# A change to a kernel

A Trainium2 kernel in Tile. Each change is traced through the code before it is run; then its result is given, and at the end why.

## The inputs

From the reference program:

~~~python
D_MODEL = 1024
BATCH = 1
SEQ = 1024
DEPTH = 2
CHUNK = 64
N_EVEN = (DEPTH + 1) // 2
N_ODD = DEPTH // 2
EPS = 1e-6
S5_WIDTH = D_MODEL
S5_GROUP = 16
S5_GROUPS = S5_WIDTH // S5_GROUP
S5_STATE = 64
RET_HEADS = 8
RET_DK = D_MODEL // (2 * RET_HEADS)
RET_DV = D_MODEL // RET_HEADS
RET_QK = RET_HEADS * RET_DK
RET_WIDTH = RET_HEADS * RET_DV
ROPE_BASE = 10000.0
AB_IN = 2 * S5_WIDTH + 2 * RET_QK + 2 * RET_WIDTH
AB_MIX = S5_WIDTH + RET_WIDTH
CONV_WIDTH = D_MODEL
CONV_K = 31
C_IN = 3 * CONV_WIDTH
kernel_name = 'hybrid_s5_retention_conformer_conv'
_drawn_inputs = setup_inputs
def setup_inputs(seed: int = 0) -> dict:
    key = jax.random.key(seed)
    ks = jax.random.split(key, 24)
    f32 = jnp.float32
    nrm = lambda k, shape, s: jax.random.normal(k, shape, f32) * s
    G, N, H = S5_GROUPS, S5_STATE, S5_GROUP
    a_re = -0.5 + nrm(ks[4], (N_EVEN, G, N), 0.01)
    a_im = math.pi * jnp.arange(N, dtype=f32)[None, None, :] + nrm(ks[5], (N_EVEN, G, N), 0.01)
    log_dt = jax.random.uniform(ks[6], (N_EVEN, G), f32, math.log(1e-3), math.log(1e-1))
    return {
        'x': nrm(ks[0], (BATCH, SEQ, D_MODEL), 1.0),
        'norm_g': 1.0 + nrm(ks[1], (DEPTH, D_MODEL), 0.01),
        'final_g': 1.0 + nrm(ks[2], (D_MODEL,), 0.01),
        'w_in_ab': nrm(ks[3], (N_EVEN, D_MODEL, AB_IN), D_MODEL ** -0.5),
        's5_a_re': a_re,
        's5_a_im': a_im,
        's5_log_dt': log_dt,
        's5_b_re': nrm(ks[7], (N_EVEN, G, N, H), (2.0 * H) ** -0.5),
        's5_b_im': nrm(ks[8], (N_EVEN, G, N, H), (2.0 * H) ** -0.5),
        's5_c_re': nrm(ks[9], (N_EVEN, G, H, N), (2.0 * N) ** -0.5),
        's5_c_im': nrm(ks[10], (N_EVEN, G, H, N), (2.0 * N) ** -0.5),
        's5_d': nrm(ks[11], (N_EVEN, S5_WIDTH), 1.0),
        's5_glu_w': nrm(ks[12], (N_EVEN, S5_WIDTH, S5_WIDTH), S5_WIDTH ** -0.5),
        's5_glu_b': nrm(ks[13], (N_EVEN, S5_WIDTH), 0.01),
        'w_out_ab': nrm(ks[14], (N_EVEN, AB_MIX, D_MODEL), AB_MIX ** -0.5),
        'w_in_c': nrm(ks[15], (N_ODD, D_MODEL, C_IN), D_MODEL ** -0.5),
        'conv_w': nrm(ks[16], (N_ODD, CONV_K, CONV_WIDTH), CONV_K ** -0.5),
        'conv_b': nrm(ks[17], (N_ODD, CONV_WIDTH), 0.01),
        'conv_ln_g': 1.0 + nrm(ks[18], (N_ODD, CONV_WIDTH), 0.01),
        'conv_ln_b': nrm(ks[19], (N_ODD, CONV_WIDTH), 0.01),
        'w_out_c': nrm(ks[20], (N_ODD, CONV_WIDTH, D_MODEL), CONV_WIDTH ** -0.5),
    }
def setup_inputs(seed=0):
    import zlib
    import numpy as np
    out = dict(_drawn_inputs(seed))
    spreads = {}
    factors = {'norm_g': 5.542,
     'final_g': 30.85,
     's5_a_re': 64.0,
     's5_a_im': 50.504,
     's5_log_dt': 51.168,
     's5_b_re': 64.0,
     's5_b_im': 64.0,
     's5_c_re': 64.0,
     's5_c_im': 64.0,
     's5_glu_b': 8.0,
     'conv_b': 8.0,
     'conv_ln_g': 49.534,
     'conv_ln_b': 47.93}
    for name, (base, spread) in spreads.items():
        noise = np.random.default_rng([zlib.crc32(name.encode()), seed]).standard_normal(out[name].shape)
        drawn = base * np.exp(spread * noise) if base else spread * noise
        out[name] = __import__('jax').numpy.asarray(drawn.astype(out[name].dtype))
    for name, factor in factors.items():
        out[name] = (out[name] * factor).astype(out[name].dtype)
    return out
~~~

## The kernel

This version passes the check below. Parts that the changes do not touch are left out, as marked.

~~~python
import math
from contextlib import ExitStack, nullcontext, contextmanager
from itertools import chain
import numpy as np
import concourse.bass as bass
import concourse.tile as tile
from concourse import mybir
from concourse.masks import make_identity
F32 = mybir.dt.float32
F32R = mybir.dt.float32r
I32 = mybir.dt.int32
AF = mybir.ActivationFunctionType
# ... lines 13 to 15 left out
P = 128
D = 1024
T = 1024
KB = 8
HALF = 512
NH = 8
EPS = 1e-6
CONV_K = 31
MAGIC = 12582912.0
N0, HOLD = 4, 2
WARM = 14
# ... lines 27 to 33 stand in the diff
LANES = 2
ORDER = (
# ... lines 36 to 48 left out
    ('SP', ('t_d', 2), ('wf_k1', 0)),
    ('Pool', ('cs2_1', 0), ('te7_1_0', 1)),
    ('Pool', ('s2q0_0', 1), ('cq_1', 5)),
    ('PE', ('mm_oc0_1_0', 6), ('mm_oc1_1_0', 8)),
# ... lines 53 to 70 stand in the diff
    ('Activation', ('gu2_1', 0), ('rs_7_0', 0)),
# ... lines 72 to 78 stand in the diff
    ('DVE', ('ysl1_0', 0), ('gu2_3', 0)),
    ('DVE', ('ysl3_0', 0), ('gu2_2', 0)),
)
def s5_order():
    seq = []
# ... lines 84 to 99 left out
def mv(ap):
    return ap.rearrange("p (a c) -> p c a", a=LANES)
def un(ap):
    return ap.rearrange("p (c a) -> p a c", a=LANES)
def nat(ap):
    return ap.rearrange("p (a c) -> p a c", a=LANES)
V_NG0, V_NG1, V_FG, V_GLUB, V_CB, V_LNG, V_LNB = range(7)
class Halves:
    def __init__(self, tiles):
        self.tiles = [t[:].rearrange("p (k n) -> p k n", k=KB // 2) for t in tiles]
    def __getitem__(self, i):
        p, kb, n = i
        return self.tiles[kb // (KB // 2)][p, kb % (KB // 2), n]
class Trunk:
    TAPS = (5, 5)
    def __init__(self, ctx, tc, A, out, dbg=None):
        self.ctx, self.tc, self.nc, self.A, self.out = ctx, tc, tc.nc, A, out
        self.dbg = dbg or {}
    def pool(self, name, bufs=1, space=None, stack=None, side=None):
        kw = {"space": space} if space is not None else {}
        if side is not None:
            kw["side"] = side
        if space is not DRAM:
            kw["reuse_waits"] = "tile"
        return (stack or self.ctx).enter_context(self.tc.tile_pool(name=name, bufs=bufs, **kw))
    def bank(self, name, aux=True):
        p = self.ps_aux if aux else self.ps_mm
        return p.tile([P, HALF], F32, name=name, tag="aux" if aux else "mm")
    def vec(self, which, kb):
        return self.vecs[:, which * KB + kb: which * KB + kb + 1]
    def plan(self):
# ... lines 131 to 145 stand in the diff
        seq += [(q, f"glu{i}") for i, q in enumerate(glu)]
        def wo(h):
            return [q for nb in range(8) for q in ((A["w_out"][nb], f"wos{nb}_{h}"),
                                                   (A["w_out"][8 + nb], f"wor{nb}_{h}"))]
# ... lines 150 to 160 left out
    def wnext(self, name, ahead=2):
        assert self.wseq[self.wgot][1] == name, (self.wseq[self.wgot][1], name)
        for i in range(self.wgot, min(self.wgot + ahead + 1, len(self.wseq))):
            if i not in self.wissued:
                self.wissued[i] = self.wload(*self.wseq[i])
        self.wgot += 1
        return self.wissued.pop(self.wgot - 1)
    def wahead(self, n):
        for i in range(self.wgot, self.wgot + n):
            if i not in self.wissued:
                self.wissued[i] = self.wload(*self.wseq[i])
# ... lines 172 to 175 left out
        tiles = None
        for tiles in self.wload_pieces(src, name, [D], [self.nc.vector if name[:2] in LO_V or name[:3] in LO_V else self.nc.gpsimd]):
# ... lines 178 to 184 left out
        wf = self.wp.tile([P, D], F32, name=f"wf_{name}", tag="wf", bufs=3)
        wh = self.wp.tile([P, KB, P], F32R, name=f"wh_{name}", tag="wh", bufs=3)
# ... lines 187 to 190 left out
            tiles = [self.op_tile(self.opA, "A1", f"wl{i}_{name}") for i in range(2)]
# ... lines 192 to 194 left out
        wl = self.wp.tile([P, KB, P], F32R, name=f"wl_{name}", tag="wl", bufs=3)
# ... lines 196 to 200 left out
        wf = self.wp.tile([P, D], F32, name=f"wf_{name}", tag="wf", bufs=3)
        wh = self.wp.tile([P, KB, P], F32R, name=f"wh_{name}", tag="wh", bufs=3)
        wl = self.wp.tile([P, KB, P], F32R, name=f"wl_{name}", tag="wl", bufs=3)
# ... lines 204 to 212 left out
    def mm3(self, ps, w, kb, x, start, stop, more=False):
        nc = self.nc
        wh, wl = w
        xh, xl = x
        xh, xl = mv(xh), mv(xl)
# ... lines 218 to 221 left out
    def gemm(self, ps, w, xs, hold=None):
        seq = [(w, xs, kb) for kb in range(KB)]
        self.gemm_seq(ps, seq, hold)
    def gemm_seq(self, ps, seq, hold=None):
# ... lines 226 to 230 left out
    def op_tile(self, pool, tag, name):
        return pool.tile([P, HALF], F32R, name=name, tag=tag)
    def run(self):
        tc, nc, A = self.tc, self.nc, self.A
        self.ps_mm = self.pool("ps_mm", 3, PSUM)
        self.cp = self.pool("cp")
        self.wp = self.pool("wp")
        self.opA = self.pool("opA", 16)
        self.dram = self.pool("dram", 1, DRAM)
        self.ident = self.cp.tile([P, P], F32, name="ident")
        make_identity(nc, self.ident)
        self.ones = self.cp.tile([P, P], F32, name="ones")
# ... lines 243 to 255 left out
        self.gs_d = dt("gs_d", [D, T])
        self.gr_d = dt("gr_d", [D, T])
        self.yn_d = dt("yn_d", [D, T])
# ... lines 259 to 264 stand in the diff
                self.layer0_front(st)
            with ExitStack() as st:
                self.ps_aux = self.pool("ps_aux", 5, PSUM, stack=st)
                self.retention(st)
        with ExitStack() as st:
            self.layer0_back_and_layer1(st)
        self.order(s5_order() + list(ORDER))
    def order(self, pairs):
# ... lines 273 to 279 left out
            key = i.engine.name, t.tensor.name.rsplit("_", 1)[0]
            n = seen[key] = seen.get(key, -1) + 1
            byname[(*key, n)] = i
        for engine, late, early in pairs:
            self.tc.add_manual_dep(byname[(engine, *late)], byname[(engine, *early)].name, mybir.DependencyInfo(
                mybir.DependencyClass.NoSync, mybir.DependencyReason.DATA), reason="order")
    def layer0_front(self, st):
        tc, nc, A = self.tc, self.nc, self.A
        sp = self.pool("s5c", 1, stack=st)
        uv = self.pool("uv", 1, stack=st)
        early, aux = ExitStack(), ExitStack()
        self.ps_aux = self.pool("ps_aux0", 5, PSUM, stack=aux)
        ev = self.pool("ev", 1, stack=early)
        xs = [[None] * KB for _ in range(2)]
# ... lines 294 to 308 left out
        for _ in range(WARM):
            nc.tensor.matmul(idle[:, :P], self.ones[:], self.ones[:], start=True, stop=True)
        acc = [self.bank(f"ss{h}") for h in range(2)]
        wp = [self.wload_pieces(*self.wseq[0], [256, 768], [nc.vector, nc.vector]),
              self.wload_pieces(*self.wseq[1], [D], [nc.gpsimd])]
        w2 = [next(w) for w in wp]
        self.wgot = 2
        xhs = []
        for kb in range(KB):
# ... lines 318 to 336 left out
        for kb in range(KB):
            with self.tc.issue_after(split.ins), self.tc.issue_after(xhs[min(2 * kb + 5, 2 * KB - 1)].ins):
                squares(kb)
        self.xs = xs
        u01 = [[self.bank(f"mm_u{nb}_{h}", aux=nb == 1 or h == 1) for h in range(2)] for nb in range(2)]
        for kb in range(KB):
# ... lines 343 to 350 left out
        self.Rtok = self.mid.tile([P, 8], F32, name="Rtok")
# ... lines 352 to 365 left out
        for kb in range(1, KB):
# ... lines 367 to 374 left out
        def u_block(nb):
            ut = uv.tile([P, 8, P], F32, name=f"ut_{nb}", tag="ut", bufs=2)
            def evac(h, ps):
                r = self.R[:, h * HALF:(h + 1) * HALF]
                o = ut[:, ::-1, h * 64:(h + 1) * 64].rearrange("p j (a m) -> p j a m", a=LANES)
                with self.tc.issue_after(self.u_evac[0].ins) if nb == 1 else nullcontext():
                    self.u_evac[nb] = nc.vector.tensor_tensor(
                        o, ps[:].rearrange("p (m j a) -> p j a m", j=8, a=LANES),
                        r.rearrange("p (a m j) -> p j a m", j=8, a=LANES), op=ALU.mult)
# ... lines 384 to 389 left out
        def gate_block(nb, w, dst):
            gt = uv.tile([P, T], F32, name=f"gt_{nb}", tag="ut", bufs=2)
            def evac(h, ps):
                c = slice(h * HALF, (h + 1) * HALF)
                nc.vector.tensor_tensor(nat(gt[:, c]), un(ps[:]), nat(self.R[:, c]), op=ALU.mult)
                nc.scalar.activation(gt[:, c], gt[:, c], AF.Silu)
            scaled(nb, w, f"g{nb}", evac)
            k = nb % 8
            nc.scalar.dma_start(dst[k * P:(k + 1) * P], gt[:])
        for nb in range(3):
            u_block(nb)
        with self.tc.issue_after(xdma.ins), self.tc.issue_after(r_diag.ins):
            zero = ev.tile([P, P], F32, name="zero")
# ... lines 403 to 408 stand in the diff
        u_block(4)
        self.s5_turned(ev)
        early.close()
        self.s5 = self.pool("s5w", 1, stack=st)
        self.s5_first = self.s5_load(0)
        for nb in range(5, 8):
            u_block(nb)
# ... lines 416 to 421 stand in the diff
                self.s5_states(B)
                if B:
# ... lines 424 to 435 stand in the diff
                       bufs=1 if nb == 0 else 3)
        self.squared = nc.scalar.activation(sq[:], t[:], AF.Square)
        if nb == 0:
            accs[(key, h)] = [sq[:]]
        elif nb < KB - 1:
# ... lines 441 to 445 left out
    def chained(self, made, last=None):
        for ins in made:
            if last is not None:
                self.tc.add_manual_dep(ins.ins, last.ins.name, mybir.DependencyInfo(
                    mybir.DependencyClass.NoSync, mybir.DependencyReason.DATA), reason="chained")
            last = ins
        return last
# ... lines 453 to 465 left out
    def rsqrt(self, dst, src, scale=1.0, pool=False):
# ... lines 467 to 474 left out
    def spread_split(self, ps, r4, pool, name, slots=(("dg", 1), ("sq", 1)), low_scalar=False):
        v, nb = self.nc.vector, r4.shape[1]
        parts = pool.tile([P, 2, nb], F32R, name=f"{name}_hl", tag="hl", bufs=2)
# ... lines 478 to 491 left out
    def spread(self, ps, r4, pool, name, tag="dg", bufs=1, more=()):
# ... lines 493 to 500 left out
    def wide_rsqrt(self, ps, pool, name, scale=1.0, table=None):
        nc, v = self.nc, self.nc.vector
        y, half = (pool.tile([P, HALF], F32, name=f"{name}_{tag}", tag=tag, bufs=1) for tag in ("dg", "sq"))
# ... lines 504 to 514 left out
        ps = self.bank(f"{name}_R")
# ... lines 516 to 518 left out
    def rstd(self, parts, pool, name, idle=0):
# ... lines 520 to 522 left out
        ps = self.bank(f"{name}_ps", aux=not idle)
        self.token_sums([(ps, a) for a in parts])
        if idle:
            wait = self.bank(f"{name}_wait", aux=False)
            with self.tc.issue_after(self.last_stat.ins):
                for _ in range(idle):
                    self.last_idle = nc.tensor.matmul(wait[:, :P], self.ones[:], self.ones[:], start=True, stop=True)
        r4 = pool.tile([P, 4], F32, name=f"{name}_r4", tag="r4", bufs=2)[:, :nb]
        self.rsqrt(r4, ps[:, 0:64 * nb].rearrange("p (b x) -> p b x", x=64)[:, :, 0], 1.0 / D)
        rp = self.bank(f"{name}_R", aux=not idle)
# ... lines 533 to 538 left out
        return rp
    def s5_params(self, sp, tp):
        nc, A = self.nc, self.A
        v = nc.vector
        n_ = [0]
        NP = 32
# ... lines 545 to 551 stand in the diff
            if s2 is None:
                v.tensor_scalar(o[:], a, s1, None, op0=op0)
# ... lines 554 to 557 left out
            return eng.tensor_tensor(o, a, b, op=op)
        def load(name, shape, pool=sp):
# ... lines 560 to 566 stand in the diff
        self.bd = [sp.tile([P, NP, 32], F32, name=f"s5_bd{c}") for c in "ri"]
# ... lines 568 to 574 stand in the diff
            ts(x, x_ap, -87.33, ALU.max, 88.37, ALU.min)
            k = t()
# ... lines 577 to 593 left out
        live = t()
# ... lines 595 to 643 left out
        def cmul(orr, oi, ar, ai, brr, bii, shape, eng=v):
# ... lines 645 to 662 left out
        self.r8 = t(keep="s5_r8")
# ... lines 664 to 717 left out
        x2 = [tp.tile([P, 2, NP, 16], F32, name=f"s5bb{i}", tag="sq", bufs=2) for i in range(2)]
        x1 = [x2[i // 2][:, i % 2] for i in range(4)]
        gp = nc.gpsimd
# ... lines 721 to 723 left out
        tt(x1[3], br[:], bc(cfi), ALU.mult, gp)
        tt(self.bb[0][:], x1[0], x1[1], ALU.subtract, gp)
        tt(self.bb[1][:], x1[2], x1[3], ALU.add, gp)
    def big(self, name, tag, bufs):
        return self.s5.tile([P, 4, P], F32, name=name, tag=tag, bufs=bufs)
    def outer(self, B, o_r, o_i, ar, ai, br, bi, view, op_r=ALU.subtract, op_i=ALU.add):
# ... lines 730 to 736 stand in the diff
    def s5_bank(self, tag, B):
        return self.ps_s5.tile([P, HALF], F32, name=f"{tag}_{B}", tag=tag)
    def s5_turned(self, pool):
        nc = self.nc
        self.pt_d = self.dram.tile([2, 2, P, P], F32, name="pt_d")
        ps = self.bank("turn")
        for c in range(2):
# ... lines 744 to 750 stand in the diff
            for g in range(2):
                r = slice(64 * g, 64 * g + 64)
                with self.tc.issue_after(copied.ins):
                    nc.scalar.copy(q[r, :, 16 * g:16 * g + 16], t[r])
# ... lines 755 to 769 left out
        for bank, t in ((pr, ptr), (pi, pti)):
# ... lines 771 to 779 left out
    def s5_tables(self, B):
        nc, w = self.nc, self.s5
        gp, v = nc.gpsimd, nc.vector
# ... lines 783 to 787 left out
        vt = lambda ap: ap.rearrange("p q (a b) -> p q a b", b=16)
        ea = lambda t: t[:, 0:8, qs].rearrange("p a q -> p q a").unsqueeze(3).broadcast_to([P, 4, 8, 16])
        eb = lambda t: t[:, 0:16, qs].rearrange("p b q -> p q b").unsqueeze(2).broadcast_to([P, 4, 8, 16])
        made = [self.outer(B, Tc[:], Ts[:], ea(self.e2[0]), ea(self.e2[1]), eb(self.e1[0]), eb(self.e1[1]), vt)]
        W3 = w.tile([P, 2, 4, 9 * 16], F32, name=f"W3_{B}", tag="W3", bufs=2)
        made.append(self.outer(B, W3[:, 0], W3[:, 1], pj(self.pr), pj(self.pi), bj(self.cr), bj(self.nci), vm,
                           ALU.add, ALU.subtract))
# ... lines 795 to 801 stand in the diff
        with self.tc.issue_after(self.pt_load.ins) if B == 1 else nullcontext():
            self.u_load = self.nc.sync.dma_start(U[:], self.u_d[B].rearrange("j h g m -> (j h) g m"))
        return U
    def s5_states(self, B):
        nc, w = self.nc, self.s5
        gp, v = nc.gpsimd, nc.vector
        q0 = 4 * B
        W3, Tc, Ts, R8, W2 = self.s5_tab.pop(B)
        U = self.s5_load(B) if B else self.s5_first
        V = []
        for c in range(2):
            ps = self.s5_bank(f"v{c}", B)
            for q in range(4):
                for g2 in range(2):
                    r = slice(64 * g2, 64 * g2 + 64)
                    last_v = nc.tensor.matmul(ps[r, q * P:(q + 1) * P], W2[c][:, q, r], U[:, 2 * q + g2, :],
# ... lines 818 to 831 left out
    def s5_scan(self, B):
        nc, w = self.nc, self.s5
        v = nc.vector
        U, W3, V, Tc, Ts, R8, kp, Kg = self.s5_open.pop(B)
        kd = self.k_d[B]
        self.s5_turn = self.y_last
        for g in range(8):
            nc.sync.dma_start(bass.AP(tensor=kd.tensor, offset=kd.offset + 112 * P + 16 * g,
# ... lines 840 to 846 stand in the diff
        t2, t4 = (fl(self.big(f"m{i}_{B}", "tmpV", 4)) for i in range(2))
        v.tensor_tensor(t2, vi, ts, op=ALU.mult)
        v.tensor_tensor(t4, vr, ts, op=ALU.mult)
        v.tensor_tensor(vr, vr, tc, op=ALU.mult)
        v.tensor_tensor(vi, vi, tc, op=ALU.mult)
        v.tensor_tensor(vr, vr, t2, op=ALU.add)
        v.tensor_tensor(vi, vi, t4, op=ALU.subtract)
        for z in (vr, vi):
            v.tensor_tensor_scan(z, fl(R8), z, 0.0, op0=ALU.mult, op1=ALU.add)
        S = w.tile([P, 2, 4, P], F32, name=f"S_{B}", tag="S", bufs=1)
# ... lines 857 to 859 left out
        t2, t3 = (self.big(f"d{i}_{B}", "tmpV", 4) for i in range(2))
        v.tensor_tensor(c0(t2), c0(zi), c0(Ts), op=ALU.mult)
        v.tensor_tensor(c0(t3), c0(zr), c0(Ts), op=ALU.mult)
# ... lines 863 to 868 left out
    def s5_local(self, B):
        U, Wd, W3, S = self.s5_back[B]
# ... lines 871 to 874 left out
    def s5_out(self, B):
# ... lines 876 to 878 left out
        ps = [self.s5_bank(f"y{g2}", B) for g2 in range(2)]
# ... lines 880 to 891 left out
        last = self.chained(products(), self.kp_last if B < 7 else None)
        if B < 7:
            self.y_last = last
        for g2 in range(2):
# ... lines 896 to 901 stand in the diff
        for i, cb in enumerate((k, k + 4)):
# ... lines 903 to 911 stand in the diff
        (b11, b12), (b21, b22) = ((y[:, :HALF], y[:, HALF:]) for y in yns)
        v = nc.vector
        yield
        with self.tc.issue_after(self.last_raw.ins):
            v.tensor_tensor(b22, b22, b12, op=ALU.subtract)
            v.tensor_tensor(b12, b12, b11, op=ALU.subtract)
# ... lines 918 to 921 left out
            hi = rp.tile([P, T], F32R, name=f"th{i}_{k}", tag="yp", bufs=1)
# ... lines 923 to 926 left out
    def glu_sums(self, g, tag):
# ... lines 928 to 934 left out
        with self.tc.issue_after(self.last_raw.ins):
            v.tensor_tensor(a22, a21, a22, op=ALU.add)
            v.tensor_tensor(a21, a11, a21, op=ALU.subtract)
            v.tensor_tensor(a11, a22, a11, op=ALU.subtract)
            v.tensor_tensor(a12, a12, a11, op=ALU.subtract)
        with self.tc.issue_after(self.last_swap.ins):
            for i in range(2):
                nc.sync.dma_start(self.ws_d[i, m, :, :, c].rearrange("p j k n -> p j (k n)"), q[i])
# ... lines 943 to 966 stand in the diff
                    nc.scalar.preload_act_table_set("gelu_apprx_tanh_and_others")
                parts = self.y_pass(rq, pair)
# ... lines 969 to 977 left out
            def turned():
# ... lines 979 to 982 left out
            if pair < 3:
                with self.tc.issue_after((self.ons[0] if pair in (1,) else self.masked[1]).ins):
                    if pair == 0:
                        self.glu_sums(2, "swp")
                    else:
                        next(parts, None)
    def ret_proj(self, pair):
# ... lines 990 to 997 stand in the diff
        def project(nm):
            w = self.wnext(f"{nm}{pair}")
            raw = raws[nm] = self.rq.tile([P, T], F32, name=f"{nm}raw_{pair}", tag="raw", bufs=2)
            for h in range(2):
                c = slice(h * HALF, (h + 1) * HALF)
                ps = self.bank(f"mm_{nm}{pair}_{h}", aux=False)
# ... lines 1004 to 1006 left out
        def turn(nm, behind=None):
            raw, tab = raws[nm], tabs[nm]
            swp = self.rq.tile([P, T], F32, name=f"{nm}swp_{pair}", tag="swp", bufs=2)
# ... lines 1010 to 1013 left out
            cs = [slice(h * HALF, (h + 1) * HALF) for h in range(2)]
# ... lines 1015 to 1022 left out
        last = project("q")
# ... lines 1024 to 1027 left out
        if pair % 2 == 0:
            for add in qadds:
# ... lines 1030 to 1081 stand in the diff
            ps = self.bank(f"ktp{hf}_{pair}")
# ... lines 1083 to 1091 stand in the diff
        turned()
        S = rp.tile([P, 8, P], F32, name=f"S_{pair}", tag="S", bufs=1)
        for hf in range(2):
            ps = self.bank(f"kv{hf}_{pair}")
# ... lines 1096 to 1115 left out
        for hf in range(2):
# ... lines 1117 to 1129 left out
        for hh in range(2):
# ... lines 1131 to 1134 left out
        todo = []
        for hf in range(2):
# ... lines 1137 to 1161 left out
                on = rp.tile([P, 4, P], F32, name=f"on_{h}_{hf}", tag="on", bufs=3)
# ... lines 1163 to 1174 left out
        for hh in range(2):
# ... lines 1176 to 1181 left out
    def layer0_back_and_layer1(self, st):
        nc, A = self.nc, self.A
        v, gp = nc.vector, nc.gpsimd
        lp = self.lp
        opB = self.pool("opB", 16, stack=st)
        self.ps_aux = self.pool("ps_aux1", 1, PSUM, stack=st)
# ... lines 1188 to 1195 left out
                        f2 = self.wp.tile([P, 2, HALF], F32, name=f"{name}f{i}", tag="wf", bufs=3)
                    f = f2[:, i % 2, :]
                else:
                    f = lp.tile([P, HALF], F32, name=f"{name}f{i}", tag="tp", bufs=3)[:]
                nc.sync.dma_start(f, part)
                a, b = (self.op_tile(self.opA, f"A{h}", f"{name}{q}{i}") for q in "hl")
# ... lines 1202 to 1206 left out
        B = lambda j, h: [self.yn_d[rows(4 * j + k), hs(h)] for k in range(4)]
# ... lines 1208 to 1210 left out
                ops = [self.op_tile(self.opA, f"A{h}", f"{name}{q}{k}") for q in "hl"]
# ... lines 1212 to 1215 left out
        b11, b21 = load_split(B(0, 0), "y11", 0, True), load_split(B(1, 0), "y21", 0, True, self.last_kt)
# ... lines 1217 to 1221 left out
        def product(ps, w, a, x, more=False):
            for k in range(4):
                self.mm3(ps[:], w, 4 * a + k, (x[k][0][:], x[k][1][:]), k == 0 and not more, k == 3, more)
        def spare(name, n):
            return ps_cv.tile([P, HALF], F32, name=name, tag=("cv", "cn")[n % 2])
        held, zs_ = [], {}
        def gated(nb, h, z, turned=False):
# ... lines 1229 to 1244 left out
                a, b = (self.op_tile(opB, f"B{h}", f"ys{q}{nb}_{h}") for q in "hl")
# ... lines 1246 to 1265 left out
        t4 = load_sum("yt4", 1, 0, 0)
        for i, x in ((6, t2), (7, t3), (4, t4)):
            for m in range(2):
# ... lines 1269 to 1273 left out
                for a in range(2):
# ... lines 1275 to 1281 left out
                    else:
                        total = v.tensor_tensor((u2 if i == 6 else u3)[n][:], u2[n][:], ps[:], op=ALU.add)
# ... lines 1284 to 1331 left out
                a, b = (self.op_tile(self.opA, f"A{h}", f"h1{q}{kb}_{h}") for q in "hl")
# ... lines 1333 to 1385 left out
                    s0 = lp.tile([P, HALF], F32, name=f"tp{nb}_{h}_0", tag="tp", bufs=3)
# ... lines 1387 to 1389 left out
                        sk = lp.tile([P, HALF], F32, name=f"tp{nb}_{h}_{k}", tag="tp", bufs=3)
# ... lines 1391 to 1403 left out
                    e0 = lp.tile([P, HALF], F32, name=f"te{nb}_{h}_0", tag="tp", bufs=3)
                    nc.scalar.mul(e0[:], u[:, NT[h]:NT[h] + HALF], cw[:, nb, NT[h]:NT[h] + 1])
                    for k in range(NT[h] + 1, NT[h] + more):
                        ek = lp.tile([P, HALF], F32, name=f"te{nb}_{h}_{k}", tag="tp", bufs=3)
# ... lines 1408 to 1431 left out
            sm = lp.tile([P, HALF], F32, name=f"cs_{h}", tag="cs", bufs=1)
# ... lines 1433 to 1441 left out
        def csquare(h, nb, bank=None):
            sq = bank or (self.opA.tile([P, HALF], F32, name=f"cvq{nb}_{h}", tag="A1") if h else
                  lp.tile([P, HALF], F32, name=f"cvq{nb}_{h}", tag="sq", bufs=1))
# ... lines 1445 to 1455 left out
            sm = lp.tile([P, HALF], F32, name=f"cs2_{h}", tag="cs", bufs=1)
# ... lines 1457 to 1631 left out
        for h in range(2):
# ... lines 1633 to 1668 left out
            with self.at(430000):
# ... lines 1670 to 1676 left out
                sums, spread = self.last_stat, self.last_spread
# ... lines 1678 to 1688 left out
def _shape_constants():
    f = np.float32
    c = {}
    half = 32
# ... lines 1693 to 1697 left out
    gam = 1.0 - 2.0 ** (-5.0 - np.arange(NH, dtype=np.float64))
    i = np.arange(P, dtype=np.float64)
    qd = 0.125 * gam[:, None] ** ((np.arange(T) % P)[None, :] + 1.0)
    qdec = np.repeat(qd.reshape(4, 2, 1, T), 64, axis=2).reshape(4, P, 1, T)
    c["rope_q"] = (rope[None] * qdec).astype(f)
    jj, ii = np.meshgrid(i, i, indexing="ij")
# ... lines 1704 to 1714 stand in the diff
    f = np.float32
    A = {}
    A["xT"] = inp["x"][0].T.reshape(KB, P, T)
    w = inp["w_in_ab"][0]
    s5p = np.arange(D).reshape(8, 8, 16).transpose(0, 2, 1).reshape(D)
    order = np.concatenate([w[:, 0:1024][:, s5p], w[:, 1024:2048][:, s5p], w[:, 4096:5120], w[:, 2048:3072]],
# ... lines 1721 to 1729 stand in the diff
    A["w_out"] = np.concatenate([_blocks(wo[:1024][s5p]), _blocks(wo[1024:])], 0)
    A["w_c"] = _blocks(inp["w_in_c"][0])
    A["w_out_c"] = _blocks(inp["w_out_c"][0])
    col = lambda v: v.reshape(KB, P).T
    A["vecs"] = np.concatenate([col(inp["norm_g"][0]), col(inp["norm_g"][1]), col(inp["final_g"]),
# ... lines 1735 to 1766 left out
~~~

## The check

Each version is built for the chip and then run in the instruction-level simulator with its race detector on. The run must end, and the outputs must be finite and agree with the reference within bounds. A version can fail by a data race, a semaphore race, a deadlock, NaN or inf, wrong values, a read of memory that it has not written, or a refusal by the build. The simulator fills memory that was never written with NaN and refuses most reads of bytes that still belong to an earlier tile. Tile gives a tile its slot at its first write; tiles of one tag take their slots in the order in which the code first writes them, while other ready work may be reordered; a deadlock over slots is found when the kernel is built.

## Change 1, to the kernel above

~~~diff
--- before.py
+++ after.py
@@ -27,7 +27,7 @@
 RMM = 5
 IDLE = 4
 TWICE = ("wo", "cb", "ca", "cg")
-LO_V = {f"g{i}" for i in range(1, 10)} | {"u4", "u5", "u6", "wos", "wor"}
+LO_V = {"va", "vb", "vc", "vd", "ve", "vf", "vg", "vh", "vi", "vj", "vk", "vl"} | {f"g{i}" for i in range(1, 10)} | {"u4", "u5", "u6", "wos", "wor"}
 NORM_TAP = 23, 11
 G0 = 3
 MORE = {(1, 6): 4}
@@ -53,18 +53,12 @@
     ('DVE', ('ss0', 0), ('xl_7_1', 0)),
     ('DVE', ('ss1', 0), ('xl_7_1', 0)),
     ('Activation', ('wh_glu3', 0), ('sg0_0', 0)),
-    ('Pool', ('qswp_0', 0), ('wl_v0_0_3', 0)),
-    ('Pool', ('qswp_0', 1), ('wl_v0_0_3', 0)),
-    ('Activation', ('yn_4', 0), ('wh_v0_0_2', 0)),
-    ('SP', ('gs1_0', 0), ('wf_v0_1_2', 0)),
-    ('Activation', ('y21h0', 0), ('v_3', 6)),
     ('Pool', ('yg6_1', 0), ('wl_glu13', 0)),
     ('DVE', ('y22l2', 0), ('gu3_2', 0)),
     ('Pool', ('yg5_1', 0), ('wl_glu12', 0)),
     ('PE', ('mm_wo0_0', 42), ('mm_wo1_0', 8)),
     ('Activation', ('y22h3', 0), ('mm_gluy0', 0)),
     ('DVE', ('y22l3', 0), ('mm_gluy1', 0)),
-    ('Activation', ('yn_2', 0), ('v_2', 4)),
     ('PE', ('mm_g8_1', 18), ('kp_0', 7)),
     ('PE', ('mm_g9_0', 0), ('kp_0', 7)),
     ('Activation', ('wh_glu2', 0), ('rs_6_0', 0)),
@@ -72,7 +66,6 @@
     ('DVE', ('kraw_3', 0), ('sc0_2', 1)),
     ('DVE', ('kraw_3', 0), ('sc1_2', 1)),
     ('DVE', ('yn_6', 1), ('sc1_2', 1)),
-    ('Activation', ('y11h2', 0), ('v_3', 5)),
     ('DVE', ('th1_3', 0), ('y11l3', 0)),
     ('SP', ('t_d', 14), ('y21f2', 1)),
     ('Activation', ('wh_glu7', 0), ('ysh3_0', 0)),
@@ -131,15 +124,22 @@
         A = self.A
         seq = [(A["w_u01"][nb] if nb < 2 else A["w_ab"][nb], f"u{nb}") for nb in range(8)]
         seq += [(A["w_ab"][nb], f"g{nb}") for nb in range(8, 24)]
+        quads = lambda w: lambda i, j, m: w[i, m, :, j]
+        summed = lambda d: lambda n, m: d[n // 2, m, :, n % 2]
+        self.wv_d = self.dram.tile([2, 2, P, 2, KB, P], F32, name="wv_d")
+        quad, sums = quads(A["w_v"]), summed(self.wv_d)
+        val = [q for f in (lambda m: quad(0, 0, m), lambda m: quad(0, 1, m), lambda m: sums(0, m), lambda m: sums(2, m),
+                           lambda m: quad(1, 1, m), lambda m: sums(3, m), lambda m: sums(1, m)) for q in (f(0), f(1))]
+        val = [(q, f"v{chr(97 + i)}") for i, q in enumerate(val)]
         for p in range(4):
-            seq += [(A["w_ab"][28 + p], f"k{p}"), (A["w_ab"][24 + p], f"q{p}")]
+            k, q = (A["w_ab"][28 + p], f"k{p}"), (A["w_ab"][24 + p], f"q{p}")
+            seq += [k, q]
             if p == 0:
-                seq += [(A["w_v"][j], f"v{p}_{h}_{j}") for h in range(2) for j in range(4)]
-            elif p > 1:
-                seq += [(A["w_v"][2 * p + i], f"v{p}_{i}") for i in range(2)]
+                seq += val[:12]
+            elif p == 2:
+                seq[-1:] = [*val[12:], q]
         self.ws_d = self.dram.tile([2, 2, P, 2, KB, P], F32, name="ws_d")
-        quad = lambda i, j, m: A["w_glu"][i, m, :, j]
-        sums = lambda n, m: self.ws_d[n // 2, m, :, n % 2]
+        quad, sums = quads(A["w_glu"]), summed(self.ws_d)
         glu = [q for m in range(2) for q in (quad(0, 0, m), quad(0, 1, m))]
         glu += [q(m) for q in (lambda m: sums(0, m), lambda m: sums(2, m), lambda m: quad(1, 1, m)) for m in range(2)]
         glu += [sums(n, m) for m in range(2) for n in (3, 1)]
@@ -259,6 +259,7 @@
         self.yr_d = dt("yr_d", [D, T])
         self.t_d = dt("t_d", [2, 2, HALF, T])
         self.x1_d = dt("x1_d", [D, T])
+        self.tx_d = dt("tx_d", [KB, P, T])
         with ExitStack() as mid:
             self.mid = self.pool("mid", 1, stack=mid)
             with ExitStack() as st:
@@ -403,6 +404,7 @@
             nc.gpsimd.memset(zero[:], 0.0)
             nc.sync.dma_start(self.k_d[:, :112].rearrange("b r c -> r b c"),
                               zero[:112].unsqueeze(1).broadcast_to([112, 8, P]))
+            self.turn_pool = sp
             self.s5_params(sp, ev)
         self.s5_tab, self.s5_back, self.s5_open, self.s5_last = {}, {}, {}, None
         u_block(3)
@@ -416,6 +418,7 @@
         aux.close()
         self.ps_s5 = self.pool("ps_s5", 1, PSUM, stack=st)
         self.s5_tables(0)
+        self.sums_open = []
         for nb in range(8, 24):
             B = (nb - 8) // 2
             if nb % 2 == 0:
@@ -424,12 +427,14 @@
                     self.s5_out(B - 1)
                 self.s5_scan(B)
                 self.s5_local(B)
+                self.sums_step(B)
             w = self.wnext(f"g{nb}")
             with self.tc.issue_after(self.s5_turn.ins) if nb % 2 == 0 and B else nullcontext():
                 gate_block(nb, w, self.gs_d if nb < 16 else self.gr_d)
             if nb % 2 and B < 7:
                 self.s5_tables(B + 1)
         self.s5_out(7)
+        self.sums_step(8)
     def square_sum(self, pool, t, nb, h, key, accs, bank=None):
         nc = self.nc
         sq = bank() if bank else pool.tile([P, HALF], F32, name=f"{key}q{nb}_{h}", tag="sacc" if nb == 0 else "ev",
@@ -545,7 +550,7 @@
         def t(shape=(NP,), dt=F32, keep=None):
             n_[0] += 1
             if keep:
-                return sp.tile([P, *shape], dt, name=keep)
+                return (tp if keep in ("s5_dt", "s5_mag", "s5_cos", "s5_sin", "s5_cfr", "s5_cfi") else sp).tile([P, *shape], dt, name=keep)
             return tp.tile([P, *shape], dt, name=f"s5t{n_[0]}", tag=f"s5t_{'x'.join(map(str, shape))}_{dt}",
                            bufs=4 if shape[0] in (3, 4, 8) else 8)
         def ts(o, a, s1, op0, s2=None, op1=None):
@@ -560,7 +565,7 @@
             q = pool.tile([P, *shape], F32, name=f"s5_{name}")
             nc.sync.dma_start(q[:], A[name])
             return q
-        prm = load("s5_prm", (3, NP))
+        prm = load("s5_prm", (3, NP), tp)
         are, aim, ldt = prm[:, 0, :], prm[:, 1, :], prm[:, 2, :]
         br, bi = load("s5_br", (NP, 16), tp), load("s5_bi", (NP, 16), tp)
         self.cr, self.nci = load("s5_cr", (NP, 16)), load("s5_ci", (NP, 16))
@@ -568,7 +573,6 @@
         for q in self.bd:
             nc.gpsimd.memset(q[:], 0.0)
         self.dd = load("s5_dd", (8, 16))
-        self.m01 = load("s5_m01", (P,))
         v.tensor_scalar(self.nci[:], self.nci[:], -1.0, None, op0=ALU.mult)
         def expf(x_ap, keep=None):
             x = t()
@@ -730,7 +734,7 @@
         gp = self.nc.gpsimd
         for o, op, (a0, b0), (a1, b1) in ((o_r, op_r, (ar, br), (ai, bi)), (o_i, op_i, (ar, bi), (ai, br))):
             n = o.shape[2]
-            t = self.s5.tile([P, 4, 9 * 16], F32, name=f"o_{B}", tag="tmpP", bufs=2)[:, :, :n]
+            t = self.s5.tile([P, 4, 9 * 16], F32, name=f"o_{B}", tag="tmpP", bufs=1)[:, :, :n]
             yield gp.tensor_tensor(view(t), a1, b1, op=ALU.mult)
             yield gp.tensor_tensor(view(o), a0, b0, op=ALU.mult)
             yield gp.tensor_tensor(o, o, t, op=op)
@@ -744,7 +748,7 @@
             for a in range(2):
                 nc.tensor.transpose(ps[:, (2 * c + a) * P:(2 * c + a + 1) * P],
                                     self.pc[c][:, 4 * a:4 * a + 4, :].rearrange("p a b -> p (a b)"), self.ident[:])
-        t = self.mid.tile([P, 4, P], F32, name="turned")
+        t = self.turn_pool.tile([P, 4, P], F32, name="turned")
         copied = nc.scalar.copy(t[:].rearrange("p q n -> p (q n)"), ps[:])
         nc.scalar.dma_start(self.pt_d[:].rearrange("c a r n -> r (c a) n"), t[:])
         for q, t in zip(self.bd, self.bb):
@@ -795,7 +799,8 @@
         self.s5_last = self.chained(chain(*made), self.s5_last)
         R8 = self.big(f"R8_{B}", "R8", 1)
         for q in range(4):
-            nc.scalar.mul(R8[:, q, :], self.m01[:], self.r8[:, 4 * B + q:4 * B + q + 1])
+            nc.scalar.mul(R8[:, q, 1:], self.ones[:, 1:], self.r8[:, 4 * B + q:4 * B + q + 1])
+        nc.scalar.mul(R8[:, :, 0], self.ones[:, :4], 0.0)
         self.s5_tab[B] = W3, Tc, Ts, R8, self.s5_w2(B)
     def s5_load(self, B):
         U = self.s5.tile([P, 8, P], F32, name=f"U_{B}", tag="U", bufs=2)
@@ -840,7 +845,7 @@
                                       ap=[[P, 16], [16 * P, 8], [1, 16]]),
                               Kg[16 * g:16 * g + 16].rearrange("p (j o) -> p j o", j=8))
         Wd = w.tile([P, 8, P], F32, name=f"Wd_{B}", tag="Wd", bufs=1)
-        nc.sync.dma_start(Wd[:], bass.AP(tensor=kd.tensor, offset=kd.offset, ap=[[P, P], [16 * P, 8], [1, P]]))
+        self.wd_load = nc.sync.dma_start(Wd[:], bass.AP(tensor=kd.tensor, offset=kd.offset, ap=[[P, P], [16 * P, 8], [1, P]]))
         fl = lambda t: t[:].rearrange("p q n -> p (q n)")
         tc, ts = fl(Tc), fl(Ts)
         vr, vi = V[0][:], V[1][:]
@@ -896,6 +901,50 @@
             self.yb_copy = nc.scalar.copy(yb[:].rearrange("p (q g) m -> p q g m", g=2)[:, :, g2, :],
                            ps[g2][:].rearrange("p (q m) -> p q m", q=4))
         nc.scalar.dma_start(self.y_d[B].rearrange("i h g m -> (i h) g m"), yb[:])
+    def sums_step(self, B):
+        nc, gp = self.nc, self.nc.gpsimd
+        stores = []
+        for dst, b in self.sums_open:
+            (b11, b12), (b21, b22) = ((t[:] for t in q) for q in b)
+            x = dst[0] == "x"
+            made = [lambda: gp.tensor_tensor(b22, b22, b12, op=ALU.subtract),
+                    lambda: gp.tensor_tensor(b12, b12, b11, op=ALU.subtract),
+                    lambda: gp.tensor_tensor(b11, b22, b11, op=ALU.add),
+                    lambda: gp.tensor_tensor(b21, b21, b11, op=ALU.subtract)] if x else [
+                    lambda: gp.tensor_tensor(b22, b21, b22, op=ALU.add),
+                    lambda: gp.tensor_tensor(b21, b11, b21, op=ALU.subtract),
+                    lambda: gp.tensor_tensor(b11, b22, b11, op=ALU.subtract),
+                    lambda: gp.tensor_tensor(b12, b12, b11, op=ALU.subtract)]
+            self.s5_last = self.chained((f() for f in made), self.s5_last)
+            stores.append((dst, b))
+        todo = {2: ("x0",), 3: ("x1",), 4: ("x2",), 5: ("x3",), 6: ("w0", "w1"), 7: ("w2", "w3")}.get(B, ())
+        self.sums_open = []
+        def place(name, i, h, load):
+            g = int(name[1])
+            half = slice(h * HALF, (h + 1) * HALF)
+            if name[0] == "x":
+                return (self.A["xT"] if load else self.tx_d)[g + 4 * i, :, half]
+            w = self.A["w_v"] if load else self.wv_d
+            return w[i, g // 2, :, h, g % 2 * 4:g % 2 * 4 + 4].rearrange("p k n -> p (k n)")
+        def store():
+            for name, b in stores:
+                for i in range(2):
+                    for h in range(2):
+                        nc.sync.dma_start(place(name, i, h, False), b[i][h][:])
+            stores.clear()
+        with self.tc.issue_after(self.wd_load.ins):
+            if not todo:
+                store()
+            for name in todo:
+                b = [[None] * 2 for _ in range(2)]
+                for n, (i, h) in enumerate(((0, 0), (0, 1), (1, 0), (1, 1))):
+                    if n == 3:
+                        store()
+                    t = b[i][h] = self.s5.tile([P, HALF], F32, name=f"sm{name}{i}{h}", tag="sm", bufs=8)
+                    nc.sync.dma_start(t[:], place(name, i, h, True))
+                    if name[0] == "x":
+                        nc.scalar.mul(t[:], t[:], self.vec(V_NG0, int(name[1]) + 4 * i))
+                self.sums_open.append((name, b))
     def y_pass(self, rp, k):
         nc = self.nc
         yns = []
@@ -903,9 +952,8 @@
             yt = rp.tile([P, 8, P], F32, name=f"yp_{cb}", tag="yp", bufs=1)
             nc.sync.dma_start(yt[:], self.y_d[cb].rearrange("i h g m -> (h g) i m"))
             yn = rp.tile([P, P, 8], F32, name=f"yn_{cb}", tag="ynt", bufs=2)
-            with self.tc.issue_after((self.last_v if i else self.third_v).ins) if k == 2 else nullcontext():
-                for m in ((slice(0, 64), slice(64, P)) if k in (1, 2, 3) else (slice(0, P),)):
-                    nc.scalar.activation(yn[:, m], yt[:, :, m].rearrange("p i m -> p m i"), AF.Gelu_apprx_tanh)
+            for m in ((slice(0, 64), slice(64, P)) if k in (1, 2, 3) else (slice(0, P),)):
+                nc.scalar.activation(yn[:, m], yt[:, :, m].rearrange("p i m -> p m i"), AF.Gelu_apprx_tanh)
             yn = yn[:].rearrange("p m i -> p (m i)")
             nc.sync.dma_start(self.yn_d[cb * P:(cb + 1) * P], yn)
             yns.append(yn)
@@ -943,24 +991,28 @@
     def retention(self, st):
         nc, A = self.nc, self.A
         rp = self.rp = self.pool("ret", 1, stack=st)
-        early = ExitStack()
+        early, made = ExitStack(), ExitStack()
         rq = self.rq = self.pool("retq", 1, stack=early, side="right")
+        vw = self.pool("retv", 14, stack=made)
         self.rk = rq.tile([P, 2, T], F32, name="ropek")
         nc.sync.dma_start(self.rk[:], A["rope_k"])
         self.g128 = rp.tile([P, 4], F32, name="g128")
         nc.sync.dma_start(self.g128[:], A["ret_g128"])
+        self.kdec = rp.tile([P, NH], F32, name="kdec")
+        nc.sync.dma_start(self.kdec[:], A["ret_kdec"])
         ahead = None
         for pair in range(4):
             cur = list(ahead or self.ret_proj(pair))[-1]
             ahead = pair == 1 and self.ret_proj(pair + 1)
             if ahead:
                 next(ahead)
-            for g, tag in (((0, "swp"), (1, "raw")), (), ((3, "raw"),), ())[pair]:
+                self.ret_values_last()
+            for g, tag in (((0, "swp"), (1, "swp")), (), ((3, "raw"),), ())[pair]:
                 self.glu_sums(g, tag)
             if pair == 0:
-                V = self.ret_values_wide()
-            elif pair > 1:
-                V = self.ret_values(pair)
+                V = self.ret_values(vw)
+                made.close()
+                self.rb = self.pool("retb", 1, stack=st)
             with ExitStack() as held:
                 if pair:
                     held.enter_context(self.tc.issue_after(self.last_rs.ins))
@@ -990,8 +1042,7 @@
         nc, A, rp = self.nc, self.A, self.rp
         mask = rp.tile([P, 2, P], F32, name=f"retmask_{pair}", tag="retmask", bufs=2)
         nc.sync.dma_start(mask[:], A["ret_mask"][:, 2 * pair:2 * pair + 2])
-        kdec = rp.tile([P, 2, 64], F32, name=f"kdec_{pair}", tag="kdec", bufs=2)
-        nc.sync.dma_start(kdec[:], A["ret_kdec"][:, 2 * pair:2 * pair + 2])
+        kdec = self.kdec[:, 2 * pair:2 * pair + 2]
         tq = self.rq.tile([P, 2, T], F32, name=f"ropeq_{pair}", tag="ropeq", bufs=1)
         nc.sync.dma_start(tq[:], A["rope_q"][pair])
         raws, tabs = {}, {"k": self.rk, "q": tq}
@@ -1030,52 +1081,78 @@
                 add()
             qadds = ()
         yield krot, qrot, qadds, mask, kdec
-    def ret_values(self, pair):
+    def ret_values(self, vw):
+        nc, v = self.nc, self.nc.vector
+        V = {(i, h): self.rp.tile([P, 4, HALF], F32, name=f"v_{i}{h}", tag="v", bufs=4) for i in range(2) for h in range(2)}
+        us = [self.bank(f"mm_v{b}") for b in range(4)]
+        cs = lambda h: slice(h * HALF, (h + 1) * HALF)
+        xq = lambda k0, h: self.xs[h][k0:k0 + 4]
+        def sums(name, k0, h):
+            res = []
+            for i in range(2):
+                f = self.rq.tile([P, 2, HALF], F32, name=f"{name}f{i}", tag="raw", bufs=2)
+                nc.sync.dma_start(f[:], self.tx_d[k0 + 2 * i:k0 + 2 * i + 2, :, cs(h)].rearrange("k p t -> p k t"))
+                for k in range(2):
+                    a, b = (self.op_tile(vw, "t", f"{name}{q}{2 * i + k}") for q in "hl")
+                    nc.scalar.copy(a[:], f[:, k])
+                    nc.gpsimd.tensor_tensor(b[:], f[:, k], a[:].bitcast(F32), op=ALU.subtract)
+                    res.append((a, b))
+            return res
+        def evac(i, h, of):
+            for b in range(4):
+                nc.scalar.mul(nat(V[i, h][:, b, :]), un(us[b][:]), self.Rtok[:, 4 * of + b:4 * of + b + 1])
+        def added(i, h, us=us):
+            for b in range(4) if isinstance(us, list) else us:
+                o = nat(V[i, h][:, b, :])
+                v.scalar_tensor_tensor(o, un(us[b][:]), self.Rtok[:, 4 * h + b:4 * h + b + 1], o, op0=ALU.mult, op1=ALU.add)
+        self.v_added, self.v_got = added, 0
+        product = lambda x, fresh: self.ret_product(us, x, fresh)
+        t2 = sums("xt2", 0, 0)
+        product(xq(0, 0), True)
+        for b in range(4):
+            nc.scalar.copy(V[1, 1][:, b, :], us[b][:])
+        product(xq(4, 0), False)
+        for b in range(4):
+            nc.scalar.mul(nat(V[0, 0][:, b, :]), un(us[b][:]), self.Rtok[:, b:b + 1])
+            nc.scalar.copy(us[b][:], V[1, 1][:, b, :])
+        t3 = sums("xt3", 4, 1)
+        product(t2, False)
+        evac(0, 1, 1)
+        t4 = sums("xt4", 4, 0)
+        product(t3, False)
+        evac(1, 1, 1)
+        t1 = sums("xt1", 0, 1)
+        product(t4, False)
+        evac(1, 0, 0)
+        product(t1, True)
+        added(1, 1)
+        added(0, 1)
+        return lambda p, b, hh: V[p < 2, b // 4][:, b % 4, (2 * (p % 2) + hh) * P:(2 * (p % 2) + hh + 1) * P]
+    def ret_values_last(self):
         nc = self.nc
-        wv = [self.wnext(f"v{pair}_{i}") for i in range(2)]
-        vt = self.rp.tile([P, 8, 256], F32, name=f"v_{pair}", tag="v", bufs=2)
-        for b in range(8):
-            ps = self.bank(f"mm_v{pair}_{b}", aux=False)
-            h, o = b // 4, (b % 4) * P
-            for kb in range(KB):
-                xh, xl = self.xs[h][kb]
-                i, k4 = kb // 4, kb % 4
-                wh = wv[i][0][:].rearrange("p (k a) n -> p k (a n)", a=2)[:, k4, :]
-                wl = wv[i][1][:].rearrange("p (k a) n -> p k (a n)", a=2)[:, k4, :]
-                wh, wl = mv(wh), mv(wl)
-                nc.tensor.matmul(ps[:, :256], xh[:, o:o + P], wh, start=kb == 0, stop=False)
-                nc.tensor.matmul(ps[:, :256], xh[:, o:o + P], wl, start=False, stop=False)
-                nc.tensor.matmul(ps[:, :256], xl[:, o:o + P], wh, start=False, stop=kb == KB - 1)
-            self.last_v = nc.scalar.mul(nat(vt[:, b, :]), un(ps[:, :256]), self.Rtok[:, b:b + 1])
-            if b == 2:
-                self.third_v = self.last_v
-        return lambda p, b, hh: vt[:, b, hh * P:(hh + 1) * P]
-    def ret_values_wide(self):
+        ws = [[t[:].rearrange("p (k a) n -> p k (a n)", a=4) for t in self.wnext(f"v{c}")] for c in "mn"]
+        for b in range(4):
+            ps = self.bank(f"mm_w{b}", aux=False)
+            o = slice(b * P, (b + 1) * P)
+            for k in range(4):
+                (xh, xl), wk, wj = self.xs[1][4 + k], *(mv(t[:, k % 2, :]) for t in ws[k // 2])
+                for n, (l, r) in enumerate(((xh, wk), (xh, wj), (xl, wk))):
+                    nc.tensor.matmul(ps[:], l[:, o], r, start=k == n == 0, stop=k == 3 and n == 2)
+            self.v_added(0, 1, {b: ps})
+    def ret_product(self, us, x, fresh):
         nc = self.nc
-        res = []
-        for h in range(2):
-            vt = self.rp.tile([P, 4, HALF], F32, name=f"v_0_{h}", tag="v", bufs=2)
-            pss = [self.bank(f"mm_v0_{h}_{b}") for b in range(4)]
-            for j in range(4):
-                wh, wl = (t[:].rearrange("p (k a) n -> p k (a n)", a=4)
-                          for t in self.wnext(f"v0_{h}_{j}", 1 if h and j == 3 else 2))
-                for b in range(4):
-                    o = slice(b * P, (b + 1) * P)
-                    for k in range(2):
-                        kb = 2 * j + k
-                        xh, xl = self.xs[h][kb]
-                        wk, wj = mv(wh[:, k, :]), mv(wl[:, k, :])
-                        nc.tensor.matmul(pss[b][:], xh[:, o], wk, start=kb == 0, stop=False)
-                        nc.tensor.matmul(pss[b][:], xh[:, o], wj, start=False, stop=False)
-                        nc.tensor.matmul(pss[b][:], xl[:, o], wk, start=False, stop=kb == KB - 1)
+        for m in range(2):
+            wh, wl = (t[:].rearrange("p (k a) n -> p k (a n)", a=4) for t in self.wnext(f"v{chr(97 + self.v_got)}"))
+            self.v_got += 1
             for b in range(4):
-                last = nc.scalar.mul(nat(vt[:, b, :]), un(pss[b][:]), self.Rtok[:, 4 * h + b:4 * h + b + 1])
-            res.append(vt)
-        with self.tc.issue_after(last.ins):
-            self.wahead(2)
-        return lambda p, b, hh: res[b // 4][:, b % 4, (2 * p + hh) * P:(2 * p + hh + 1) * P]
+                o = slice(b * P, (b + 1) * P)
+                for k in range(2 * m, 2 * m + 2):
+                    (xh, xl), wk, wj = x[k], mv(wh[:, k % 2, :]), mv(wl[:, k % 2, :])
+                    for n, (l, r) in enumerate(((xh, wk), (xh, wj), (xl, wk))):
+                        nc.tensor.matmul(us[b][:], l[:, o], r, start=fresh and k == n == 0, stop=k == 3 and n == 2,
+                                         **({} if fresh else {"skip_group_check": True}))
     def ret_heads(self, pair, K, Q, qadds, mask, kdec, V, turned, scored):
-        nc, rp = self.nc, self.rp
+        nc, rp = self.nc, self.rb
         v = nc.vector
         kt = rp.tile([P, 8, P], F32, name=f"kt_{pair}", tag="kt", bufs=1)
         for hf in range(2):
@@ -1083,9 +1160,9 @@
             for b in range(4):
                 t0 = (4 * hf + b) * P
                 nc.tensor.transpose(ps[:, b * P:(b + 1) * P], K[:, t0:t0 + P], self.ident[:])
-            kd = kdec[:].rearrange("p h d -> p (h d)")
-            self.last_kt = v.tensor_tensor(kt[:, 4 * hf:4 * hf + 4, :], ps[:].rearrange("p (b d) -> p b d", b=4),
-                                           kd.unsqueeze(1).broadcast_to([P, 4, P]), op=ALU.mult)
+            heads = lambda ap: ap.rearrange("p b (h d) -> p b h d", h=2)
+            self.last_kt = v.tensor_tensor(heads(kt[:, 4 * hf:4 * hf + 4, :]), ps[:].rearrange("p (b h d) -> p b h d", b=4, h=2),
+                                           kdec.unsqueeze(1).unsqueeze(3).broadcast_to([P, 4, 2, 64]), op=ALU.mult)
         with self.tc.issue_after(self.last_kt.ins):
             for add in qadds:
                 add()
@@ -1704,11 +1781,8 @@
     ok = ~((ii < 64) & (jj >= 64))
     m = np.where(ok[:, None, :], gam[None, :, None] ** (np.abs(ii - jj) - (ii + 1.0))[:, None, :], 0.0)
     c["ret_mask"] = m.astype(f)
-    c["ret_kdec"] = np.repeat((gam[None, :] ** (127.0 - i)[:, None])[:, :, None], 64, axis=2).astype(f)
+    c["ret_kdec"] = (gam[None, :] ** (127.0 - i)[:, None]).astype(f)
     c["ret_g128"] = np.repeat((gam ** 128.0).reshape(4, 2).T, 64, axis=0).astype(f)
-    m01 = np.ones((P, P), f)
-    m01[:, 0] = 0.0
-    c["s5_m01"] = m01
     return {k: np.ascontiguousarray(v) for k, v in c.items()}
 def layout(inp):
     inp = {k: np.asarray(v) for k, v in inp.items()}
@@ -1721,9 +1795,8 @@
                            axis=1)
     A["w_ab"] = _blocks(order)
     A["w_u01"] = np.ascontiguousarray(A["w_ab"][:2].reshape(2, P, 2, 4, P).transpose(2, 1, 3, 0, 4)).reshape(2, P, KB, P)
-    wv = w[:, 3072:4096].reshape(2, 4, P, 4, 256)
-    A["w_v"] = wv.transpose(3, 0, 2, 1, 4).reshape(8, P, KB, P)
-    A["w_v"][:4] = w[:, 3072:3584].reshape(4, 2, P, HALF).transpose(0, 2, 1, 3).reshape(4, P, KB, P)
+    wv = np.roll(w[:, 3072:4096], HALF, axis=1).reshape(2, 2, 2, P, 2, HALF)
+    A["w_v"] = np.ascontiguousarray(wv.transpose(4, 1, 3, 0, 2, 5)).reshape(2, 2, P, 2, KB, P)
     wg = inp["s5_glu_w"][0][s5p][:, s5p].reshape(2, 4, P, 2, 2, 2, P)
     A["w_glu"] = np.ascontiguousarray(wg.transpose(3, 4, 2, 0, 5, 1, 6)).reshape(2, 2, P, 2, KB, P)
     wo = inp["w_out_ab"][0]
~~~

### Trace

1. The hunks in order.
- `LO_V` gains "va".."vl": those low halves go to the Vector engine. "vm" and "vn" go to GpSimd.
- `ORDER` loses six pairs naming `wl_v0_0_3`, `wh_v0_0_2`, `wf_v0_1_2`, `v_3`, `v_2`.
- `plan` adds DRAM `wv_d` and a 14-entry value list: 12 after q0, two between k2 and q2.
- `tx_d` [8,128,1024] is added. `turn_pool`, `prm`, some s5 constants and `turned` move pools, `m01` goes, and `tmpP` drops to one buffer.
- `R8` is built from `ones`. `sums_step` is new (tag "sm", 8 slots).
- `y_pass` drops its ordering guards on `third_v` and `last_v`.
- `retention` gains pools `retv` (14) and `retb`, and `kdec` becomes [P,8].
- `ret_values`, `ret_values_last` and `ret_product` replace the old value products. Host layouts change.

2. Weight order. Does `wnext` see names in sequence? After pair 0 (k0, q0) `ret_product` is called six times, two weights each: a..l. Calls: xq(0), xq(4), t2, t3, t4, t1, which is six. The list is then k1, q1, k2, vm, vn, q2, k3, q3. At pair 1, `ahead = self.ret_proj(2)` and `next(ahead)` runs up to a first yield, after which `ret_values_last` takes m and n. That yield must lie between the projection of k2 and that of q2. `project("q")` stands at "last = project("q")" after omitted lines, and an unseen yield there must follow the k projection. The list placing vm, vn between k2 and q2 agrees with that. `ret_values_last` sits inside `if ahead`, so it runs once.

3. The algebra. The weights are rolled by HALF, so column half j=0 is the original columns 512..1023 and j=1 is 0..511. `A["w_v"][i, m, p, j]` has transposed axes (4,1,3,0,2,5) of the reshape (i_k, m, kk, P, j, n), giving (j, m, P, i_k, kk, n). So the first index is the column half, and the index after P is the row (k) half. `quad(i,j,m)` is then column half i, row half j. Write Bij with i = column, j = row; X1, X2 are the k halves, for token half h: xq(0,h), xq(4,h).

4. Weight sums in `sums_step`: `place` gives `w[i, g//2, :, h, ...]`, so b[i][h] is column i, row h. In the w branch: b22 = B21+B22; b21 = B11−B21; b11 = (B21+B22)−B11; b12 = B12−that = B12−B21−B22+B11. The lambdas run in order on GpSimd in place; b21 is rewritten after b22 read it, and b11's original is used by b21 first. `summed(n)` reads `d[n//2, m, :, n%2]`: n=0 is b11 = B21+B22−B11, n=1 is b12, n=2 is b21 = B11−B21, n=3 is b22 = B21+B22.

5. The x sums: `place` gives k block g+4i and token half h, so b[i][h] is X_i at token half h. Write x(i,h). b22 = x22−x12; b12 = x12−x11; b11 = x22−x12+x11; b21 = x21−that = x21−x22+x12−x11. Stored at tx_d blocks: (0,h0)=x22−x12+x11, (0,h1)=x12−x11, (4,h0)=x21−x22+x12−x11, (4,h1)=x22−x12.

Names: `sums("xt2",0,0)` reads blocks 0..3, token half 0: x11+x22−x12. xt3 = block 4, h1: x22−x12. xt4 = block 4, h0. xt1 = block 0, h1: x12−x11.

6. Products. us = x11·B11 (a,b: quad(0,0)), saved to V[1,1]. Then + x21·B12 (quad(0,1)): token half 0, column half 0, into V[0,0]. Correct. Then us = x11B11, plus t2 with sums(0): P2 = (x11+x22−x12)(B21+B22−B11). Call U2 = x11B11+P2. V[0,1] = Rtok[4..]·U2 (evac(0,1,1)). Then t3 with sums(2) = B11−B21: P3=(x22−x12)(B11−B21); U3 = U2+P3. V[1,1] = U3. Then t4 with quad(1,1)=B22: U4 = U3 + (x21−x22+x12−x11)B22. V[1,0] = U4. Expected x11·B21 + x21·B22.
Take x11 terms in U4: B11 + (B21+B22−B11) − B22 = B21. x22 terms: (B21+B22−B11)+(B11−B21)−B22=0. x12: negative of the x22 terms = 0. x21: B22. Correct.

7. Then t1 with sums(3)=B21+B22, fresh: P1=(x12−x11)(B21+B22), added to V[1,1] and V[0,1]. V[1,1]: x11: B11+B21+B22−B11−B21−B22=0; x12: −(B21+B22−B11)−(B11−B21)+B21+B22 = B21; x22: (B21+B22−B11)+(B11−B21)=B22. Correct. V[0,1]: x11: B21+B22−(B21+B22)=0; x12: B11; x22: B21+B22−B11. The last adds x22 · sums(1) = B12−B21−B22+B11, giving B12. `ret_values_last` uses xs[1][4+k] and weights m,n. Correct, and `added(0,1)` with Rtok 4+b is the token half 1 scale.

8. The selector: `V[p < 2, b//4]`; True hashes as 1, so pairs 0, 1 use column half 1, which holds original columns 0..511. V[0,1] first needs P6 at pair 2, after pair 1's addition. Correct. Does xs already carry norm_g? Then tx_d from `nc.scalar.mul(t, vec(V_NG0, ...))` matches; the old projections had only Rtok left to apply, so norm_g lies in xs or the weights. `w_ab` blocks are printed without norm_g scaling, which fits xs; the xs lines are left out.

9. Lane layout. xs tiles are token-permuted or natural? Old code evacuated `nat(vt), un(ps)` with stationary `xh[:, o:o+P]` unpermuted and moving `mv(w)`. New code is identical in form, N=512. The fresh t operands come from tx_d in natural token order; old stationary was a plain token slice. `scalar.copy` of V[1,1] raw both ways preserves order.

10. PSUM accumulation. ScalarE writes `us[b]` back after the V[0,0] evacuation; matmuls with start=False follow. The bits of the bank were set by the first `fresh` product at all 512 columns, and the Trainium skill's PSUM page says ScalarE writes neither set nor clear them, so adding continues onto the restored data. A start elsewhere in the bank would clear them, but each us bank is one whole bank tile. us takes four of five aux slots, held until `added(0,1)`. The fresh product ends with `stop` true at k == 3, n == 2 before its bank is read, so no read is mid-group; Tile orders same-bank accesses. `skip_group_check` appears; its acceptance is left open, though `mm3` with `more` suggests the like.

11. Slots of `retv`: 14 × 2 KiB, each operand a [P,512] F32R tile; each sum takes 8. t2: 8, t3: 6 now plus 2 waiting for t2's release. t2 is released by product(t2), which needs t2's own tiles, V writes, the `us` banks that ScalarE writes back, and weights. t4's first writes come after t3's; no cycle. "raw" staging has 2 slots of 4 KiB: krot/qrot projections raw for pair 0 share them; `glu_sums(1,"swp")` moved off raw. Raw tiles of pair 0 finish after rotation, whose qadds may be deferred: does qadds hold "raw"? For pair 0, `if pair % 2 == 0: for add in qadds: add()` runs inside `ret_proj`, before. Closed.

12. `vw` closes before `retb` opens on the same stack; Tile releases handle the reuse with `reuse_waits="tile"`. `ret_heads` uses `self.rb`; left-out uses of `rp` there rebind locally. `ret_proj`'s generator still uses `self.rp`. Pool stacking: `made` is closed when `ret` then `retv` are the left side's top, and `rq` is on the right. ExitStack order is fine, though `made.close()` precedes any other left pool.

13. `sums_step` slots: 4 tiles per name, 8 slots. B=2: x0 loads. B=3: sums x0, loads x1, stores x0 at n==3. B=6: x3 is open; w0 takes 4, stores x3 at its n==3, then w1 reuses x3's slots after the stores. B=7: w0 and w1 are open (8 slots); w2's first write waits on w0's release, but the stores are issued only at n==3 on the same SP queue after three loads of w2. The loads `nc.sync.dma_start(t[:], ...)` of w2 need slots held by w0 tiles whose stores come later in code.

14. Is that a cycle? At B=7 `todo` = ("w2","w3"), `stores` = w0, w1 with 8 tiles. At n=0 the tile needs a freed slot; the free needs w0's store, traced at n=3. At B=6: open x3 uses 4, w0 takes three of the other 4 before the store at n=3 and the last one after it: fits. At B=3..5: 4+4 fits. At B=7: 8+1 > 8. The slot is given at first write by the scheduler, though, and other ready work may be reordered: the stores are ready instructions with no dependence on w2's loads, so the scheduler may take them first. `issue_after(self.wd_load.ins)` only ties each to wd_load. Tags are served in write order, but stores are not writes of "sm". So no cycle in dependencies; the scheduler passes a blocked load. On SP, stores then go first.

15. Removed guards: `third_v`/`last_v` are defined only in removed code, and printed uses are gone. The `ORDER` keys for removed names go too; the remaining printed pairs name `kraw_3`, `sc0_2`, `wl_glu13`, `y11l3`. `('Pool', ('s2q0_0', 1), ('cq_1', 5))` is untouched. No printed name disappears from a surviving pair. A slip would raise at build.

16. R8: `R8[:, q, 1:]` = ones × r8, and column 0 gets `ones[:, :4]*0` = 0 at shape [P,4]. All 128 columns are written. `prm`, `s5_dt` in `tp` = `ev`, alive until `early.close()`; `s5_cfr` is used inside `s5_params`. `turned` is in sp, on stack `st`. `turned` and `s5_turned(ev)` run before close.

17. kdec: [P,2] slice, unsqueeze(1).unsqueeze(3) gives [P,1,2,1], broadcast to [P,4,2,64]; ps view [P,4,2,64]. Legal. `wv_d` tensors: tx_d and wv_d writes precede reads through Tile's DRAM tracking; all g (0..3) and i, h are stored: x0..x3 by B=6, w0,w1 at B=7, w2,w3 at B=8. The SBUF total cannot be formed from the printed lines.

18. `wnext` prefetch: `ahead=2` at g22/g23 reaches k0, q0 only; va, vb are `w_v` inputs; ve (sums) loads come during pair 0, after `sums_step(8)` traced its stores. Weight reads follow writes in trace order.

19. Weighing: the algebra, bits, DRAM order and slots hold. The riskiest access is the ScalarE rewrite of `us[b]` followed by accumulation, closed by `start=fresh and ...` with set bits. Remaining risk is space, the "sm" overlap at B=7 and rounding growth. The forecast is that it passes.

Verdict before the run: it passes the check (chance of passing: 70 in 100).

### Result

The version passed the check.

## Why change 1 passed

A near version deadlocked:

~~~text
DeadlockException: Deadlock detected!
Tile retmask_2_4373 (needed by I-4374, InstDMACopy from kernel.py::1044) is waiting for a slot of tag 'retmask' of pool 'ret' (bufs=2); all of that tag's slots are held by retmask_0_3346, retmask_1_4229.
Tile xt2l0_3523 (needed by I-3525, InstTensorTensor from kernel.py::1098) is waiting for a slot of tag 't' of pool 'retv' (bufs=1); all of that tag's slots are held by xt2h0_3522.
Tile xt3f0_3672 (needed by I-3673, InstDMACopy from kernel.py::1094) is waiting for a slot of tag 'raw' of pool 'retq' (bufs=2); all of that tag's slots are held by xt2f0_3520, xt2f1_3530.
[cut]
~~~

From that version to this one (the hunks that bear on the fault; 2 others are left out):

~~~diff
--- before.py
+++ after.py
@@ -994,5 +994,5 @@
         early, made = ExitStack(), ExitStack()
         rq = self.rq = self.pool("retq", 1, stack=early, side="right")
-        vw = self.pool("retv", 1, stack=made)
+        vw = self.pool("retv", 14, stack=made)
         self.rk = rq.tile([P, 2, T], F32, name="ropek")
         nc.sync.dma_start(self.rk[:], A["rope_k"])
~~~

The value products now build split operands in the new pool `retv`. In `sums`, each `b` is made by `nc.gpsimd.tensor_tensor(b[:], f[:, k], a[:].bitcast(F32), op=ALU.subtract)`, so the high tile `a` must stay live until its low tile `b` has been written. Both carry tag "t", and the matmuls in `ret_product` read both afterwards.

The line that keeps this right is `vw = self.pool("retv", 14, stack=made)`. One call of `sums` makes eight such tiles. Fourteen slots hold all of xt2 and six of xt3, and the rest follow once the xt2 matmuls release theirs.

The near version had `vw = self.pool("retv", 1, stack=made)`. Its message names the cycle: xt2l0 waits for a slot of tag "t" (bufs=1), held by xt2h0. The instruction that would write xt2l0 reads xt2h0, so that slot can never come free first. The rule is the message's own: a tile waits until a slot of its tag is released.

The other two waits are likely consequences. xt2f0 and xt2f1 hold "raw" because their low halves are not made, and retmask_0 is held because pair 0 lacks its values. The message is cut. Two other hunks differ between the versions and are not printed; no run with the `retv` line alone changed is shown.

On a chip. No chip run of this version is shown, and a pass in the simulator leaves that open.

The trace in hindsight. The forecast was right. Step 11 decided it for the near fault: "t2: 8, t3: 6 now plus 2 waiting" recounts correctly against 14 slots, although it did not single out the high tile that its own low tile reads.

False is step 1, "`ORDER` loses six pairs": the diff removes seven (five together, then one for `yn_2` and one for `y11h2`).

The result settles the "sm" doubt of steps 13 and 14, where eight slots are full when w2's first write is traced, and the space sum and `skip_group_check` left open in steps 10 and 17.

Steps 2 (the unseen first yield) and 8 (where norm_g is applied) rested on left-out lines. Step 14 rested on the scheduler taking ready stores first.

To carry over. When a change makes pairs of tiles under one tag, the second computed from the first, count how many must be live together, and check that the tag's bufs covers that number before the later readers can release any.
